# A change to a kernel

A Trainium2 kernel in raw Bass. Each change is traced through the code before it is run; then its result is given, and at the end why.

## The inputs

From the reference program:

~~~python
D_MODEL = 1024
BATCH = 1
SEQ = 512
DEPTH = 2
N_HEADS = 4
HEAD_DIM = 64
BR_WIDTH = N_HEADS * HEAD_DIM
N_BRANCH = 5
N_MEM = 256
ROPE_THETA = 10000.0
EPS = 1e-6
Q_BLOCK = 128
DSA_TOPK_MAX = 256
IDX_HEADS = 4
IDX_DIM = 32
KV_LATENT = 128
NSA_KV_DIM = 64
CMP_LEN = 32
CMP_STRIDE = 16
CMP_HIDDEN = 128
SLC_BLOCK = 64
SLC_TOPN = 16
WINDOW = 512
FORCE_SCORE = 1e4
N_IN = sum(n for _, n in IN_LAYOUT)
GRID_W = 64
CTX_LEN = 256
CONV_DIM = 512
CONV_WIDTH = 31
MLSTM_HEADS = 4
MLSTM_QK = 64
MLSTM_V = 128
MLSTM_CHUNK = 64
AB_SIZES = (CONV_DIM, CONV_DIM, MLSTM_HEADS * MLSTM_QK, MLSTM_HEADS * MLSTM_QK,
            MLSTM_HEADS * MLSTM_V, MLSTM_HEADS * MLSTM_V, 4 * MLSTM_HEADS)
AB_IN = sum(AB_SIZES)
AB_OUT = CONV_DIM + MLSTM_HEADS * MLSTM_V
MLA_HEADS = 16
MLA_Q_LORA = 512
MLA_KV_LORA = 256
MLA_NOPE = 64
MLA_ROPE = 32
MLA_V = 64
MLA_QK = MLA_NOPE + MLA_ROPE
MLA_IN = MLA_Q_LORA + MLA_KV_LORA + MLA_ROPE
ROPE_BASE = 10000.0
ATTN_BLOCK = 128
FFN_DIM = 2816
def setup_inputs(seed=0):
    out = dict(first_inputs(seed))
    for name, value in second_inputs(seed + 1).items():
        if name != "x":
            out[name + "_2"] = value
    return out
def setup_inputs(seed=0):
    import zlib
    import numpy as np
    out = dict(_drawn_inputs(seed))
    spreads = {}
    factors = {'norm_g': 3.399,
     'kv_norm': 8.0,
     'nsa_pe_k': 8.0,
     'nsa_pe_v': 3.702,
     'mem_norm': 8.0,
     'final_norm': 2.674,
     'ab_conv_b_2': 8.0,
     'ab_ln_g_2': 3.483,
     'ab_ln_b_2': 8.0,
     'ab_head_gain_2': 4.635,
     'mla_q_norm_2': 8.0,
     'mla_kv_norm_2': 7.474,
     'mla_q_gain_2': 8.0,
     'mla_k_gain_2': 8.0,
     'ffn_conv_b_2': 8.0}
    for name, (base, spread) in spreads.items():
        noise = np.random.default_rng([zlib.crc32(name.encode()), seed]).standard_normal(out[name].shape)
        drawn = base * np.exp(spread * noise) if base else spread * noise
        out[name] = jnp.asarray(drawn.astype(out[name].dtype))
    for name, factor in factors.items():
        out[name] = (out[name] * factor).astype(out[name].dtype)
    return out
~~~

## The kernel

This version passes the check below. Parts that the changes do not touch are left out, as marked.

~~~python
# ... lines 1 to 6 stand in the diff
F32 = mybir.dt.float32
F32R = mybir.dt.float32r
I32 = mybir.dt.int32
ALU = mybir.AluOpType
ACT = mybir.ActivationFunctionType
AX_X = mybir.AxisListType.X
P = 128
BANK = 512
# ... lines 15 to 17 left out
D_MODEL, SEQ, DEPTH, N_MEM, CTX = 1024, 512, 2, 256, 256
HEADS, HD = 4, 64
# ... lines 20 to 23 left out
CMP_LEN, CMP_STRIDE, CMP_HIDDEN = 32, 16, 128
N_CMP = (SEQ - CMP_LEN) // CMP_STRIDE + 1
TOPK = min(256, SEQ // 4)
CONV_DIM, CONV_WIDTH = 512, 31
# ... lines 28 to 32 left out
KT = D_MODEL // P
QT = SEQ // P
TOK = CTX + SEQ
SCALE = HD ** -0.5
# ... lines 37 to 52 left out
class Pack:
# ... lines 54 to 56 left out
        at = self.n
# ... lines 58 to 64 left out
    def param(self, name, idx, lead=0):
# ... lines 66 to 68 left out
        return self.add(idx.shape[1], (name, lead, full))
    def fill(self, inputs):
        out = np.zeros((P, self.n), np.float32)
        for at, n, what in self.parts:
            if isinstance(what, tuple):
                name, lead, idx = what
                a = inputs[name]
                a = a[lead] if lead is not None else a
# ... lines 77 to 81 left out
NRAW = 5
ROW, APART = 512, 256
NSPLIT = 3
AHEAD = 2
def rows_of(n, first=0):
    return first + np.arange(n * P).reshape(n, P)
# ... lines 88 to 101 left out
    def up(self, eng, key=None, by=1):
# ... lines 103 to 116 left out
        self.g, self.n, self.i, self.owner, self.place, self.before = g, n, 0, {}, {}, {}
# ... lines 118 to 120 left out
        self.place[key], self.before[key], self.owner[i] = i, self.owner.get(i), freed
    def free(self, key):
        before = self.before[key]
# ... lines 124 to 138 left out
class Graph:
    def __init__(self, nc, ctx, known):
# ... lines 141 to 152 left out
        self.owner, self.place = [None] * 8, {}
        self.top, self.tile_names, self.t_turn = 0, {}, 0
        self.turned, self.probs, self.cols, self.sigs = Slots(self, 4), Slots(self, 2), Slots(self, 3), Slots(self, 2)
# ... lines 156 to 206 left out
    def turned_at(self, key):
        return self.t.turned[self.turned.place[key]]
    def claim(self, key, i, n=1):
        prior = {self.owner[b] for b in range(i, i + n)} - {None}
        self.place[key] = i
# ... lines 212 to 218 left out
    def bank(self, key, n=1):
        return self.banks(self.place[key], n)
    def wide(self, key, lo=0, hi=None, m=P):
# ... lines 222 to 230 left out
class Weights:
    def __init__(self, g):
        self.g = g
        self.raw = [g.sb(f"weights_loaded{i}", [P, SLOT]) for i in range(NRAW)]
        self.high = [g.sb(f"weights_high{i}", [P, SLOT], None, F32R) for i in range(NSPLIT)]
        self.low = [g.sb(f"weights_low{i}", [P, SLOT], None, F32R) for i in range(NSPLIT)]
        self.chunks, self.pieces, self.splits, self.turn = [], [], [], {}
        self.freed, self.of, self.rounded, self.upto, self.lows = {}, {}, 0, {}, 0
    def loaded(self, c):
        if self.g.known is None:
# ... lines 241 to 247 stand in the diff
        assert size <= SLOT
        if not self.chunks or self.chunks[-1][0] + size > SLOT or self.chunks[-1][1] != split:
            if split:
                self.turn[len(self.chunks)] = len(self.splits)
                self.splits.append(len(self.chunks))
            self.chunks.append([0, split])
        c = len(self.chunks) - 1
        at = self.chunks[c][0]
# ... lines 256 to 261 stand in the diff
            for m in g.after(g.pe, g.event("weights_low").at(c)):
                g.pe.wait_ge(*m)
            return Split(part(self.high[s]), part(self.low[s])), c
        for m in g.after(g.pe, self.loaded(c)):
            g.pe.wait_ge(*m)
        return part(self.raw[c % NRAW]), c
# ... lines 268 to 270 left out
        signal, key = self.freed[c]
        return self.g.event(signal).at(key)
    def round(self, key, ahead=AHEAD):
        g, act = self.g, self.g.act
        upto = min(self.of[key] + ahead, len(self.chunks) - 1)
        while self.rounded <= upto:
            c = self.rounded
            self.rounded += 1
            size, split = self.chunks[c]
            if not split:
                continue
            t = self.turn[c]
            free = [self.use_done(self.splits[t - NSPLIT])] if t >= NSPLIT else []
            for m in g.after(act, self.loaded(c), *free):
                act.wait_ge(*m)
            act.copy(self.high[t % NSPLIT][:, 0:size], self.raw[c % NRAW][:, 0:size]).then_inc(
                *g.event("weights_high").up(act, c))
    def note(self, name):
        self.upto[name] = self.rounded
    def low_parts(self, name):
        g, pool = self.g, self.g.pool
        upto = len(self.chunks) if name is None else self.upto[name]
        while self.lows < len(self.splits) and self.splits[self.lows] < upto:
            t, c = self.lows, self.splits[self.lows]
            self.lows += 1
            size, s, raw = self.chunks[c][0], t % NSPLIT, self.raw[c % NRAW]
            free = [self.use_done(self.splits[t - NSPLIT])] if t >= NSPLIT else []
            for m in g.after(pool, g.event("weights_high").at(c), *free):
                pool.wait_ge(*m)
            pool.tensor_tensor(self.low[s][:, 0:size], raw[:, 0:size], self.high[s][:, 0:size],
                               ALU.subtract).then_inc(*g.event("weights_low").up(pool, c))
    def load(self, dram):
        g, sp = self.g, self.g.sp
        for c, (size, _) in enumerate(self.chunks):
# ... lines 305 to 310 left out
            sp.dma_start(self.raw[c % NRAW][:, 0:size], dram[c, :, 0:size]).then_inc(
                *g.event(f"weights_in_slot{c % NRAW}").up(sp, c, 16))
    def fill(self, inputs):
        out = np.zeros((len(self.chunks), P, SLOT), np.float32)
        for c, at, name, lead, rows, cols in self.pieces:
            a = inputs[name]
            for i in lead:
                a = a[i]
            out[c, :, at:at + rows.shape[0] * len(cols)] = (
                a[rows][:, :, cols].transpose(1, 0, 2).reshape(P, -1))
        return out
class Tall:
    def __init__(self, g, key, name, lead, nk, cols, split):
        self.g, self.half = g, (nk + 1) // 2
        whole = nk * len(cols) <= SLOT
        cuts = ((0, nk),) if whole else ((0, self.half), (self.half, nk))
        self.half = nk if whole else self.half
        self.parts = [g.weights.piece(key, name, lead, rows_of(hi - lo, lo * P), cols, split)
# ... lines 329 to 335 left out
    def __init__(self, key, x, nk, lo, hi, gain, out, sq, dim, shift=None, func=ACT.Identity, rounded=None,
                 added=False):
        self.added = added
        self.key, self.x, self.nk, self.lo, self.hi, self.gain = key, x, nk, lo, hi, gain
# ... lines 340 to 369 left out
def sums_tensor(g, n, turn):
    pe, S = g.pe, g.event
    i = g.claim(("sum", n.key), turn.next(n.nb), n.nb)
    last = n.nk - 1
    for lo in range(0, n.n, BANK):
        hi = min(lo + BANK, n.n)
        for k in (0, last) if n.added else range(n.nk):
            ready = S("squares_added").at((n.key, last - 1)) if n.added and k == 0 else S("squared").at((n.key, k))
            for m in g.after(pe, ready):
                pe.wait_ge(*m)
            done = mm(g, g.banks(i, n.nb)[:, lo:hi], g.ones, n.sq[:, k, lo:hi], k == 0, k == last)
# ... lines 381 to 415 left out
    o, part = n.rounded[k % 2][:, 0:n.n], n.out[:, k, n.lo:n.hi]
# ... lines 417 to 423 left out
def apply_vector(g, *norms):
    steps = [(n, k) for k in range(norms[0].nk) for n in norms]
    split = isinstance(norms[0].out, Split)
    for i, (n, k) in enumerate(steps):
        scaled_vector(g, n, k)
        if split and i:
# ... lines 430 to 436 stand in the diff
            for m in g.after(act, S("normed").at((n.key, k))):
                act.wait_ge(*m)
            if isinstance(n.out, Split):
                o, high = n.rounded[k % 2][:, 0:n.n], n.out[:, k, n.lo:n.hi].high
                if n.shift is None:
                    act.copy(high, o).then_inc(*S("normed_high").up(act, (n.key, k)))
                else:
                    act.activation(high, o, n.func, bias=n.shift(k)).then_inc(*S("normed_high").up(act, (n.key, k)))
            else:
# ... lines 446 to 452 stand in the diff
    return g.event("normed" if n.shift is None else "shifted").at((n.key, k))
def project(g, key, turn, cols, lead, x, name="w_in", nk=KT, first=0, spans=((0, SEQ),), when=(), each=None):
    pe = g.pe
    w, c = g.weights.piece(key, name, lead, rows_of(nk, first), cols, split=isinstance(x, Split))
# ... lines 457 to 459 left out
    for s, (lo, hi) in enumerate(spans):
        for k in range(nk):
            for m in g.after(pe, *(each[k:k + 1] if each else ())):
                pe.wait_ge(*m)
            done = mm(g, g.banks(i + s)[0:len(cols), 0:hi - lo], w[:, k, :], x[:, k, lo:hi], k == 0,
# ... lines 465 to 467 left out
def values_tensor(g, key, turn, cols, lead, x, ntile=QT, name="w_in", nk=KT, when=()):
    pe, n = g.pe, len(cols)
    w = Tall(g, key, name, lead, nk, cols, isinstance(x, Split))
# ... lines 471 to 480 left out
def copy_scalar(g, key, out, src, scale=None, when=()):
# ... lines 482 to 488 left out
def copy_vector(g, key, out, src, when=()):
# ... lines 490 to 497 left out
def pair_scalar(g, key, out, scale=1.0):
    act = g.act
    for part, o in head_halves(out):
# ... lines 501 to 504 left out
def pair_vector(g, key, out, scale=1.0):
    dve = g.dve
    for part, o in head_halves(out):
# ... lines 508 to 535 left out
    for part, o in head_halves(out):
# ... lines 537 to 563 left out
        for part, src in ((c1, t.ang), (c2, t.red), (c3, t.red)):
# ... lines 565 to 594 left out
def ada_tensor(g, l, n, turn):
    pe, S = g.pe, g.event
    per = BANK // P
    if n > 0:
        before = ("ada", l, n - 1)
# ... lines 600 to 610 left out
    key = ("ada", l, n)
    i = g.claim(key, turn.next(1))
    for part in range(ADA_PARTS):
# ... lines 614 to 630 left out
    key = ("ada", l, n)
    for part in range(ADA_PARTS):
# ... lines 633 to 636 left out
def ada_vector(g, l, n):
# ... lines 638 to 641 left out
    key, per = ("ada_columns", l, n), BANK // P
# ... lines 643 to 646 left out
    dve.scalar_tensor_tensor(
        g.t.mods[l][:, n * per:(n + 1) * per, :], g.bank(key)[:, 0:2 * per].rearrange("p (j s) -> p j s", s=2),
        1.0 if n // 2 in (1, 4) else 0.0, bias, ALU.add, ALU.add).then_inc(*S("drained").up(dve, key))
def gate_tensor(g, l, b, d, turn):
    key = ("merge_gate", l, b, d)
# ... lines 652 to 656 left out
def gate_scalar(g, l, b, d):
    act, S = g.act, g.event
    key = ("merge_gate", l, b, d)
# ... lines 660 to 662 left out
    act.activation(g.t.sig[g.sigs.place[key]][:, :], g.bank(key), ACT.Tanh, scale=0.5).then_inc(
# ... lines 664 to 670 left out
def product_vector(g, l, b, d):
    dve, S = g.dve, g.event
    key, first = ("merge_product", l, b, d), b == BRANCH_ORDER[0]
    s = g.t.sig[g.sigs.place["merge_gate", l, b, d]]
# ... lines 675 to 688 left out
def queue_last(g, eng, l):
    items = g.later[g.who[id(eng)]].items
    for d in range(KT):
        items += [("gate", l, BRANCH_ORDER[-1], d), ("product", l, BRANCH_ORDER[-1], d)]
        items += [("split", l, d - 1)] if d else []
    items.append(("split", l, KT - 1))
def queue_fox(g, eng, l):
    g.later[g.who[id(eng)]].items += [("fox", l, k) for k in range(FOX_STEPS)]
def queue_mem(g, eng, l, b):
    queue_merge(g, eng, l, b)
    items = g.later[g.who[id(eng)]].items
    at = len(items) - 2 * KT
    for k, place in enumerate(MEM_PLACES):
        items.insert(at + place + k, ("mem", l, k))
def fill_tensor(g, n=1):
    for kind, *at in g.later["tensor"].take(n):
        if kind == "ada":
            ada_tensor(g, *at, g.spare)
        elif kind == "fox":
            fox_step_tensor(g, *at, g.spare)
        elif kind == "mem":
            mem_step_tensor(g, *at, g.spare)
        elif kind == "gate":
            gate_tensor(g, *at, g.spare)
        elif kind == "product":
            product_tensor(g, *at, g.spare)
def fill_scalar(g, n=1):
    for kind, *at in g.later["scalar"].take(n):
        if kind == "ada":
            ada_scalar(g, *at)
        elif kind == "fox":
            fox_step_scalar(g, *at)
        elif kind == "mem":
            mem_step_scalar(g, *at)
        elif kind == "gate":
            gate_scalar(g, *at)
        elif kind == "split":
            split_scalar(g, *at)
        else:
            product_scalar(g, *at)
def fill_vector(g, n=1):
    for kind, *at in g.later["vector"].take(n):
        if kind == "ada":
            ada_vector(g, *at)
        elif kind == "fox":
            fox_step_vector(g, *at)
        elif kind == "mem":
            mem_step_vector(g, *at)
        elif kind == "split":
            split_vector(g, *at)
        elif kind == "product":
            product_vector(g, *at)
def left(g, eng):
    return len(g.later[g.who[id(eng)]].items)
# ... lines 743 to 749 stand in the diff
        for t in range(QT):
# ... lines 751 to 757 stand in the diff
                    for m in g.after(pe, normed(g, norm, kk)):
                        pe.wait_ge(*m)
                    done = mm(g, g.banks(first + t)[:, 0:len(cols)], g.t.h[:, kk, t * P:(t + 1) * P],
                              w[:, k, :], kk == 0, kk == KT - 1)
                if part == KT // per - 1:
                    done.then_inc(*S("projected").up(pe, ("z", l, n, t)))
# ... lines 764 to 769 stand in the diff
    act, S = g.act, g.event
# ... lines 771 to 776 stand in the diff
            z = g.t.gate[:, 2 * n:2 * n + nb, t * BR:(t + 1) * BR]
            zp = g.bank(key)[:, 0:nb * BR].rearrange("p (b c) -> p b c", b=nb)
# ... lines 779 to 789 left out
                act.activation(g.t.mix[:, t, :], g.bank(key)[:, BR:BR + 3 * HEADS], ACT.Tanh,
                               scale=0.5).then_inc(*S("mix_tanh").up(act, (l, t)))
# ... lines 792 to 797 stand in the diff
            z = g.t.gate[:, 2 * n:2 * n + nb, t * BR:(t + 1) * BR]
            zp = g.bank(key)[:, 0:nb * BR].rearrange("p (b c) -> p b c", b=nb)
# ... lines 800 to 810 left out
    def __init__(self, key, keys, mask, keep, qt, which=None):
        self.key, self.heads, self.keys, self.mask, self.keep, self.qt = key, HEADS, keys, mask, keep, qt
        self.which, self.nb, self.w = which, (keys + P - 1) // P, min(P, keys)
def probs_of(g, u):
    return g.t.probs[g.probs.place[u.key]]
def cols_of(g, u):
    return g.t.cols[g.cols.place[u.key]]
def softmax_tensor(g, units, q, keys_of, value_of, ready, extra=None, o_bank=5, opening=None):
    pe, S = g.pe, g.event
    def start(u):
        g.probs.take(u.key, ("turned_out", (u.key, u.heads - 1)))
        g.cols.take(u.key, ("drained", ("out", u.key)))
    def logits(u, h):
        i = g.claim(("logits", u.key, h), h % 2)
        out, at = g.banks(i)[:, 0:u.keys], slice(u.qt * P, (u.qt + 1) * P)
# ... lines 826 to 851 left out
    for i in range(len(units) + 1):
        u = units[i] if i < len(units) else None
        before = units[i - 1] if i else None
# ... lines 855 to 860 left out
        fill_tensor(g)
# ... lines 862 to 874 left out
        fill_tensor(g)
# ... lines 876 to 879 left out
    act, S, key = g.act, g.event, (u.key, h)
# ... lines 881 to 886 left out
    dve, S, key = g.dve, g.event, (u.key, h)
# ... lines 888 to 904 left out
        before = units[i - 1] if i else None
# ... lines 906 to 948 left out
        before = units[i - 1] if i else None
# ... lines 950 to 987 left out
    key = ("turn_branch", l, b)
# ... lines 989 to 997 left out
    key = ("turn_branch", l, b)
# ... lines 999 to 1006 left out
    h, key = g.t.h, lambda *a: ("dsa", l) + a
# ... lines 1008 to 1048 left out
    key = lambda *a: ("dsa", l) + a
# ... lines 1050 to 1077 left out
    key = lambda *a: ("dsa", l) + a
# ... lines 1079 to 1124 left out
    key, h = lambda *a: ("fox", l) + a, g.t.h
# ... lines 1126 to 1134 left out
    key = lambda *a: ("fox", l) + a
# ... lines 1136 to 1156 left out
    key = lambda *a: ("fox", l) + a
# ... lines 1158 to 1187 left out
    at = 2 * HEADS
# ... lines 1189 to 1194 left out
    key = lambda *a: ("fox", l) + a
# ... lines 1196 to 1203 left out
def sb_tensor(g, l, turn, opening):
    pe, S, t, h = g.pe, g.event, g.t.sb, g.t.h
    key = lambda *a: ("sb", l) + a
# ... lines 1207 to 1213 stand in the diff
    def scores(hd):
        j = hd // 2
# ... lines 1216 to 1245 left out
    fill_tensor(g)
    for hd in range(HEADS):
        if hd + 1 < HEADS:
            scores(hd + 1)
        fill_tensor(g)
        weights(hd)
        fill_tensor(g)
        weigh(hd)
def sb_scalar(g, l, opening):
    act, S, t = g.act, g.event, g.t.sb
    key = lambda *a: ("sb", l) + a
    for j in range(2):
# ... lines 1258 to 1264 stand in the diff
    def logs(hd):
        wt = t.wt[hd % 2]
# ... lines 1267 to 1281 left out
    fill_scalar(g)
    for hd in range(HEADS):
        if hd + 1 < HEADS:
            logs(hd + 1)
        fill_scalar(g)
        weights(hd)
        fill_scalar(g)
def sb_vector(g, l):
    dve, S, t = g.dve, g.event, g.t.sb
# ... lines 1291 to 1297 stand in the diff
        for b in range(QT):
            k = key("z", hd, b)
# ... lines 1300 to 1327 left out
    fill_vector(g)
    for hd in range(HEADS):
# ... lines 1330 to 1332 left out
        fill_vector(g, 2)
# ... lines 1334 to 1338 left out
        at = slice(i * N_CMP, (i + 1) * N_CMP)
# ... lines 1340 to 1343 left out
def compress_tensor(g, l, which, turn):
    pe, S, t = g.pe, g.event, g.t.nsa
    key = ("nsa", l, "compress", which)
    rows = ((2 * np.arange(CMP_LEN // 2)[:, None] + np.arange(P)[None, :] // HD) * HD
            + np.arange(P)[None, :] % HD)
    half = CMP_LEN // 4
    pieces = [g.weights.piece((key, lo), "nsa_wc1_" + which, (l,), rows[lo:lo + half], np.arange(CMP_HIDDEN))
# ... lines 1351 to 1362 left out
    key = ("nsa", l, "compress", which)
# ... lines 1364 to 1381 left out
def nsa_tensor(g, l, turn, opening):
    pe, S, t, h = g.pe, g.event, g.t.nsa, g.t.h
    key = lambda *a: ("nsa", l) + a
# ... lines 1385 to 1397 left out
    for which in "kv":
        compress_tensor(g, l, which, turn)
        cols = np.tile(np.arange(HD), 2) if which == "k" else np.arange(HD)
# ... lines 1401 to 1421 left out
    key = lambda *a: ("nsa", l) + a
# ... lines 1423 to 1441 left out
    key = lambda *a: ("nsa", l) + a
# ... lines 1443 to 1484 left out
    key = lambda *a: ("mem", l) + a
# ... lines 1486 to 1498 left out
    key = lambda *a: ("mem", l) + a
# ... lines 1500 to 1522 left out
    key = lambda *a: ("mem", l) + a
# ... lines 1524 to 1536 left out
    key = lambda *a: ("mem", l) + a
# ... lines 1538 to 1565 left out
def merge_out_scalar(g, l):
    act, S, n, last = g.act, g.event, next_norm(g, l), l == DEPTH - 1
    act.preload_act_table_set("natural_log_exp_and_others")
    for d in range(KT):
        if last and d < KT // 2:
# ... lines 1571 to 1575 left out
        if last and d == 5:
# ... lines 1577 to 1581 left out
        key = ("merge_out", l, d)
# ... lines 1583 to 1599 left out
def first_norm(g, l):
    return Norm(("norm", l), g.t.x, KT, 0, SEQ, lambda k: g.small.norm_g[l][k], g.t.h, g.t.merged, D_MODEL,
# ... lines 1602 to 1609 left out
def first_tensor(g):
# ... lines 1611 to 1613 left out
    g.spare = Turn(*FIRST_FILL)
    for l in range(DEPTH):
# ... lines 1616 to 1624 stand in the diff
                turn_branch_tensor(g, l, b, g.spare)
                queue_branch(g, pe, l, b)
            {2: sb_tensor, 0: dsa_tensor, 1: fox_tensor, 3: nsa_tensor, 4: mem_tensor}[b](g, l, turn, opening)
            g.reach(pe, ("closed", l, i))
        fill_tensor(g, 3)
        turn_branch_tensor(g, l, 4, g.spare)
        queue_last(g, pe, l)
        fill_tensor(g, left(g, pe))
        wide = Turn(0, 8)
        merge_out_tensor(g, l, wide)
# ... lines 1635 to 1637 left out
def first_scalar(g):
# ... lines 1639 to 1649 left out
    for l in range(DEPTH):
        queue_ada(g, act, l)
# ... lines 1652 to 1659 stand in the diff
        gates_scalar(g, l)
        g.reach(act, ("gates", l))
# ... lines 1662 to 1672 left out
        fill_scalar(g, 3)
# ... lines 1674 to 1683 left out
        fill_scalar(g, left(g, act))
# ... lines 1685 to 1691 left out
def first_vector(g):
# ... lines 1693 to 1699 left out
    for l in range(DEPTH):
# ... lines 1701 to 1706 left out
        fill_vector(g)
# ... lines 1708 to 1720 left out
        fill_vector(g, 3)
        queue_last(g, dve, l)
        fill_vector(g, left(g, dve))
# ... lines 1724 to 1737 left out
PAD = (CONV_WIDTH - 1) // 2
# ... lines 1739 to 1754 left out
def project_wide(g, key, turn, cols, name, lead, x, spans, each, nk=KT):
# ... lines 1756 to 1765 left out
def project_group(g, key, keys, turn, cols, name, lead, x, spans, each, per=2):
# ... lines 1767 to 1771 left out
    for part in range(KT // per):
# ... lines 1773 to 1795 left out
    for side, x, at, n, sq, rounded in sides[0 if with_ctx else 1:]:
        out.append(Norm((name, l, side), x, KT, 0, n, lambda k, side=side: mod(g, l, scale, k, side),
                        room.h2[:, :, at:at + n], sq, D_MODEL, rounded=rounded, added=added,
                        shift=lambda k, side=side: mod(g, l, shift, k, side)))
# ... lines 1800 to 1821 left out
def residual_vector(g, key, l, which, d, with_ctx=True):
# ... lines 1823 to 1836 left out
def conformer_tensor(g, l, norms, turn):
    pe, S, t = g.pe, g.event, g.t
    key = lambda *a: ("ab",) + a
# ... lines 1840 to 1850 left out
    i = g.claim(key("cols"), turn.next(2), 2)
# ... lines 1852 to 1855 left out
    done.then_inc(*S("projected").up(pe, key("cols")))
    half = SLOT // BANK
    for c in range(2):
# ... lines 1859 to 1861 left out
        for part in range(KT // half):
            w, ch = g.weights.piece(key("v_part", c, part), "ab_w_in_2", (0,), rows_of(half, part * half * P),
                                    AB_COL["v"], split=True)
# ... lines 1865 to 1880 left out
def conformer_scalar(g, l):
    act, S, t = g.act, g.event, g.t
    key = lambda *a: ("ab",) + a
    def gated(c):
# ... lines 1885 to 1890 left out
        act.activation(t.sig2[c % 2][:, :], g.wide(k), ACT.Sigmoid).then_inc(*S("drained").up(act, k))
        if c:
            g.weights.round(key("a", c))
    def taken(name, j):
        k = key(name, j)
        g.weights.round(k)
        if name == "q":
            for i in range(2):
# ... lines 1899 to 1901 left out
                act.copy(t.ml_q[half, 2 * j + i, :], g.wide(k)[half, :]).then_inc(*S("drained").up(act, k))
        elif name == "k":
            copy_scalar(g, k, t.ml_k[:, j, :], g.wide(k), scale=ML_QK ** -0.5)
        else:
            for m in g.after(act, S("projected").at(k)):
                act.wait_ge(*m)
            act.activation(t.mixed[:, 4 + j, :], g.wide(k), ACT.Sigmoid).then_inc(*S("drained").up(act, k))
# ... lines 1909 to 1921 left out
    for c, one, two in AB_ORDER:
        taken(*one)
        taken(*two)
        if c == 0:
            for m in g.after(act, S("forget").at("rows")):
# ... lines 1927 to 1934 left out
    copy_scalar(g, key("cols"), t.ml_cols[:, :, :].rearrange("p t c -> p (t c)"), g.bank(key("cols"), 2)[:, 0:TOK])
    for c in range(2):
        for part in range(KT // (SLOT // BANK)):
            g.weights.round(key("v_part", c, part))
        for n in range(3):
            k = key("v", 3 * c + n)
            copy_scalar(g, k, t.ml_v[:, 3 * c + n, :, 0:ML_V], g.bank(k).rearrange("p (h d) -> p h d", h=HEADS))
# ... lines 1942 to 1948 stand in the diff
    if j0 == 0 and c != LATE_CONV:
        before = ([S("drained").at(("conv", c - 1))] if c else [S("drained").at(k) for k in g.conv_before])
        for m in g.after(dve, *before):
            dve.wait_ge(*m)
    for j in range(j0, min(j0 + n, CONV_WIDTH)):
        for lo, size, at in ((0, CTX, 0), (CTX, SEQ, LAT0 - PAD)):
            if c == LATE_CONV:
                acc = t.mixed[:, c, lo:lo + size]
            else:
                acc = g.banks(6, 2)[:, BANK - CTX + lo:BANK - CTX + lo + size]
            last = j == CONV_WIDTH - 1 and lo
            for m in g.after(dve):
                dve.wait_ge(*m)
            if j == 0:
                dve.tensor_scalar(acc, t.up[:, c, at:at + size], cw[:, 0:1], g.small.conv_b[c], ALU.mult,
                                  ALU.add).then_inc(*S("convolved").up(dve))
            else:
                dve.scalar_tensor_tensor(acc, t.up[:, c, at + j:at + j + size], cw[:, j:j + 1], acc, ALU.mult,
                                         ALU.add).then_inc(*S("convolved").up(dve, c if last else None))
def conformer_vector(g, l):
    dve, S, t = g.dve, g.event, g.t
    key = lambda *a: ("ab",) + a
    groups = iter([(c, j) for c in range(LATE_CONV) for j in range(0, CONV_WIDTH, TAPS)])
    def taps(n):
        for _ in range(n):
            conv_vector(g, *next(groups))
    def gated(c):
# ... lines 1976 to 1978 left out
        dve.tensor_tensor(t.up[:, c, PAD:PAD + CTX], g.wide(k, 0, CTX), s[:, 0:CTX], ALU.mult).then_inc(
# ... lines 1980 to 1982 left out
        dve.tensor_tensor(t.up[:, c, LAT0:LAT0 + SEQ], g.wide(k, CTX, TOK), s[:, CTX:TOK], ALU.mult).then_inc(
# ... lines 1984 to 2001 left out
    dve.tensor_scalar(pre[:, :], g.wide(key("gates")), g.small.gate_bias, None, ALU.add).then_inc(
# ... lines 2003 to 2025 left out
    dve.tensor_tensor(t.ml_rows[:, :], b[:, :], cmx[:, :], ALU.subtract).then_inc(*S("forget").up(dve, "rows"))
# ... lines 2027 to 2033 left out
    conv_vector(g, LATE_CONV, 0, EARLY_TAPS)
# ... lines 2035 to 2044 left out
ML_TODO = [(d, h) for h in range(HEADS) for d in range(2)]
def seen_by(d, kb):
    if d == 0:
        return [(kb + 1, TT)] if kb + 1 < TT else []
    if kb < CT:
        return ([(0, kb)] if kb else []) + [(CT, TT)]
    return [(CT, kb)] if kb > CT else []
def ranges_of(d, kb):
    ranges = sorted(seen_by(d, kb) + [(kb, kb + 1)])
# ... lines 2054 to 2067 left out
def mlstm_tensor(g):
    pe, S, t = g.pe, g.event, g.t
    key = lambda *a: ("ml",) + a
    def rows_of_head(n):
        d, h = ML_TODO[n]
        r = 32 * d + h
        one = g.ident[0:64, r:r + 1]
        sel = bass.AP(tensor=one.tensor, offset=one.offset, ap=[[one.ap[0][0], 64], [0, P]])
        g.claim(key("rows", n), 0, 2)
        for lo, hi in BOTH:
            done = mm(g, g.wide(key("rows", n), lo, hi), sel, t.ml_rows[0:64, lo:hi], True, True)
        done.then_inc(*S("projected").up(pe, key("rows", n)))
    def scores(n):
        d, h = ML_TODO[n]
        for kb in range(TT):
            k = key("scores", n, kb)
            g.claim(k, 2 + 2 * (kb % 2), 2)
            for a, b in ranges_of(d, kb):
                for lo, hi in BOTH:
                    x0, x1 = max(a * P, lo), min(b * P, hi)
                    if x0 < x1:
                        done = mm(g, g.wide(k, x0, x1), t.ml_k[:, h // 2, kb * P:(kb + 1) * P], t.ml_q[:, h, x0:x1],
                                  True, True)
            done.then_inc(*S("projected").up(pe, k))
    def read(n):
# ... lines 2093 to 2097 left out
        for q in range(TT):
            kbs = [kb for kb in range(TT) if kb == q or any(a <= q < b for a, b in seen_by(d, kb))]
            for kb in kbs:
                done = mm(g, g.psum[:, ml_place(q):ml_place(q) + ML_V + 1], w[:, kb, q * P:(q + 1) * P],
                          t.ml_v[:, kb, h, :], kb == kbs[0], kb == kbs[-1])
        done.then_inc(*S("projected").up(pe, k))
    def mean():
        g.claim(key("mean"), 0, 2)
        for lo, hi in BOTH:
            for c in range(4):
                for m in g.after(pe, S("convolved").at(LATE_CONV)):
                    pe.wait_ge(*m)
                done = mm(g, g.wide(key("mean"), lo, hi), g.ones, t.mixed[:, c, lo:hi], c == 0, c == 3)
        done.then_inc(*S("projected").up(pe, key("mean")))
    def turned(h, bank):
# ... lines 2113 to 2116 left out
        for q in range(TT):
            done = pe.transpose(g.wide(k, q * P, (q + 1) * P), t.ml_out[:, q, h * ML_V:(h + 1) * ML_V], g.ident)
# ... lines 2119 to 2128 stand in the diff
    read(last - 1)
    turned(0, 2)
# ... lines 2131 to 2134 left out
def mlstm_scalar(g):
    act, S, t = g.act, g.event, g.t
    key = lambda *a: ("ml",) + a
    def exponentials(n):
        d, h = ML_TODO[n]
        w, rd, k = t.ml_weights[n % 3], t.ml_diag[n % 2], key("rows", n)
        freed = [S("projected").at(key("read", n - 3))] if n >= 3 else []
        for kb in range(TT):
            u = t.ml_cols[:, kb, 32 * d + h:32 * d + h + 1]
            for m in g.after(act, S("ml_diag").at(n), *freed):
                act.wait_ge(*m)
            act.activation(w[:, kb, kb * P:(kb + 1) * P], rd[:, kb, :], ACT.Exp, bias=u).then_inc(
                *S("drained").up(act, k))
            for a, b in seen_by(d, kb):
                for m in g.after(act):
                    act.wait_ge(*m)
                act.activation(w[:, kb, a * P:b * P], g.wide(k, a * P, b * P), ACT.Exp, bias=u).then_inc(
# ... lines 2152 to 2162 left out
    last, ln = len(ML_TODO), layer_norm(g)
    for n in range(last + 1):
        if n < last:
# ... lines 2166 to 2171 left out
    squares(last - 1)
    root(HEADS - 1)
    root_scalar(g, ln)
    apply_scalar(g, ln)
# ... lines 2176 to 2202 left out
def mlstm_vector(g):
    dve, S, t = g.dve, g.event, g.t
    key = lambda *a: ("ml",) + a
    def diagonal(n):
        d = ML_TODO[n][0]
        mask = g.c.ml_mask[d]
        mask6 = bass.AP(tensor=mask.tensor, offset=mask.offset, ap=[[mask.ap[0][0], P], [0, TT], [1, P]])
        freed = [S("drained").at(key("rows", n - 2))] if n >= 2 else []
        for m in g.after(dve, S("projected").at(key("rows", n)), *freed):
# ... lines 2212 to 2218 stand in the diff
        for kb in range(TT):
            k = key("scores", n, kb)
            ranges = ranges_of(d, kb)
            for a, b in ranges:
                for m in g.after(dve, S("projected").at(k), S("drained").at(key("rows", n))):
# ... lines 2224 to 2232 stand in the diff
        w = ML_V + 1
        o2 = g.banks(6, 2).rearrange("p (b c) -> p b c", b=2)
# ... lines 2235 to 2271 left out
    def gained(h):
        k = key("turned", h)
        for m in g.after(dve, S("projected").at(k)):
            dve.wait_ge(*m)
        dve.scalar_tensor_tensor(t.mixed[:, HEADS + h, :], g.wide(k), g.small.head_gain[h],
# ... lines 2277 to 2289 stand in the diff
            normalized(ended)
    for c in range(4):
        for m in g.after(dve, S("projected").at(key("mean"))):
            dve.wait_ge(*m)
        dve.scalar_tensor_tensor(t.mixed[:, c, :], g.wide(key("mean")), -1.0 / CONV_DIM, t.mixed[:, c, :], ALU.mult,
                                 ALU.add).then_inc(*S("drained").up(dve, key("mean")))
    squares_vector(g, ln, [])
    read(last - 1)
# ... lines 2298 to 2315 left out
    norms = ffn_norms(g, l)
# ... lines 2317 to 2346 left out
def latents_tensor(g, l, norms, turn):
    pe, S, t = g.pe, g.event, g.t
    each = modulated(g, norms)
    nq, nk = mla_norms(g)
# ... lines 2351 to 2353 left out
    for key, _ in LATENTS:
        g.claim(key, turn.next(2), 2)
    for part in range(KT // 2):
        w, c = g.weights.piece(("mla_first", part), "mla_w_in_2", (0,), rows_of(2, part * 2 * P), LATENT_COLS, split=True)
        for k in range(2):
            kk = part * 2 + k
            for key, at in LATENTS:
                for lo, hi in BOTH:
                    for m in g.after(pe, each(lo, kk)):
                        pe.wait_ge(*m)
                    done = mm(g, g.wide(key, lo, hi), w[:, k, at:at + P], t.mla.h2[:, kk, lo:hi], kk == 0, kk == KT - 1)
# ... lines 2365 to 2384 left out
    nq, nk = mla_norms(g)
# ... lines 2386 to 2405 left out
    nq, nk = mla_norms(g)
# ... lines 2407 to 2447 left out
    nq, nk = mla_norms(g)
# ... lines 2449 to 2474 left out
    nq, nk = mla_norms(g)
    turn = 0
# ... lines 2477 to 2512 left out
def up_vector(g):
    dve, S, t = g.dve, g.event, g.t
    nq, nk = mla_norms(g)
    def spread(x, inner):
        return bass.AP(tensor=x.tensor, offset=x.offset, ap=[list(d) for d in x.ap] + [[0, inner]])
    def finish_keys(c):
# ... lines 2519 to 2525 left out
        for n in range(TT):
# ... lines 2527 to 2531 left out
            kb = t.kr[:, n, :]
# ... lines 2533 to 2535 left out
    turn = 0
# ... lines 2537 to 2583 left out
def heads_tensor(g):
    pe, S, t = g.pe, g.event, g.t
    turn = Turn(4, 3)
    def to_features(h, step):
        which, tiles = TURNS[step]
        key = ("features", h, step)
# ... lines 2590 to 2599 left out
        key = ("mla_scores", n)
# ... lines 2601 to 2607 left out
    def turned(n):
        for part in range(2):
# ... lines 2610 to 2613 left out
            for b in range(3):
                kb = 3 * part + b
# ... lines 2616 to 2618 left out
        key = ("mla_out", s)
        g.claim(key, 7)
        for kb in range(TT):
# ... lines 2622 to 2653 left out
        key = ("features", h, step)
# ... lines 2655 to 2662 left out
        c, i, key = t.mla_cols[n // 2 % 4], n % 2, ("mla_scores", n)
# ... lines 2664 to 2675 left out
        key = ("mla_turned", n, 0)
# ... lines 2677 to 2700 left out
        c, i, key = t.mla_cols[n // 2 % 4], n % 2, ("mla_scores", n)
# ... lines 2702 to 2715 left out
        key = ("mla_turned", n, 1)
# ... lines 2717 to 2723 left out
        key = ("mla_out", s)
# ... lines 2725 to 2753 left out
        key = ("mla_w_out", d)
# ... lines 2755 to 2763 left out
    S, norms = g.event, ffn_norms(g, l)
# ... lines 2765 to 2788 left out
def ffn_in_scalar(g, l, with_ctx):
    act, S, t = g.act, g.event, g.t
    n = TOK + GAP if with_ctx else SEQ
    for f in range(FT):
# ... lines 2793 to 2796 left out
        if with_ctx:
            for m in g.after(act, S("projected").at(k), S("zeroed").at(("ffn", l)), *freed):
                act.wait_ge(*m)
            act.copy(r[:, 1:1 + CTX], g.wide(k, 0, CTX)).then_inc(*S("ffn_row").up(act))
        for m in g.after(act, S("projected").at(k), S("zeroed").at(("ffn", l)), *freed):
            act.wait_ge(*m)
        act.copy(r[:, 1 + CTX + GAP:1 + TOK + GAP], g.wide(k, CTX, TOK)).then_inc(*S("ffn_row").up(act, (l, f)))
# ... lines 2804 to 2818 left out
def ffn_in_vector(g, l, with_ctx):
# ... lines 2820 to 2823 left out
    for f in range(FT):
# ... lines 2825 to 2838 left out
        dve.tensor_tensor(a, g.wide(v, lo0, TOK), a, ALU.mult).then_inc(*S("drained").up(dve, v))
# ... lines 2840 to 2855 left out
def ffn_out_tensor(g, l, with_ctx):
    pe, S, t = g.pe, g.event, g.t
    for side, lo, hi in ffn_sides(with_ctx):
        n = hi - lo
        out = lambda d: ("ffn_out", l, side, d)
        last = []
# ... lines 2862 to 2890 left out
    steps, norms = ffn_steps(with_ctx), {n.key[2]: n for n in (mla_modulations(g) if with_ctx else [])}
# ... lines 2892 to 2915 left out
    steps, norms = ffn_steps(with_ctx), {n.key[2]: n for n in (mla_modulations(g) if with_ctx else [])}
# ... lines 2917 to 2943 left out
    turn = Turn(0, 8)
    norms = modulations(g, 0, "ab", g.t.ab, 0, 1)
# ... lines 2946 to 2954 left out
    turn = Turn(0, 8)
    norms = mla_modulations(g)
# ... lines 2957 to 2965 left out
    turn = Turn(0, 8)
    norms = ffn_norms(g, l)
# ... lines 2968 to 2978 left out
    apply_scalar(g, context_norm(g), latent_norm(g), rounds=group_parts("ab_first"))
# ... lines 2980 to 3038 left out
def pack_constants():
    common, first = Pack("common"), Pack("first")
    at = {}
# ... lines 3042 to 3071 left out
    rows = [c for h in range(HEADS) for c in (mine(h) * (r == 0) / SCALE, mine(h) * (r == 1) * 1.0)]
# ... lines 3073 to 3105 left out
        at[n] = second.param(n, four, 0)
    at["mla_kv_norm_2"] = second.param("mla_kv_norm_2", four[:, 0:2], 0)
    for n in ("mla_q_gain_2", "mla_k_gain_2"):
        at[n] = second.param(n, np.where(p < MLA_NOPE, p, -1), 0)
# ... lines 3110 to 3152 left out
    out, at = {}, 0
# ... lines 3154 to 3181 left out
        t.cols = [sb(f"softmax_cols{i}", [P, 16], s1) for i in range(3)]
# ... lines 3183 to 3233 left out
        room.part = [g.pair(f"act{i}", [P, SEQ], st) for i in range(NPART)]
# ... lines 3235 to 3331 left out
    common, first, second, at = pack_constants()
# ... lines 3333 to 3343 left out
        g.weights = Weights(g)
# ... lines 3345 to 3378 left out
~~~

## The check

Each version is built for the chip and then run in the instruction-level simulator with its race detector on. The run must end, and the outputs must be finite and agree with the reference within bounds. A version can fail by a data race, a semaphore race, a deadlock, NaN or inf, wrong values, a read of memory that it has not written, or a refusal by the build. The simulator fills memory that was never written with NaN and refuses most reads of bytes that still belong to an earlier tile.

## Change 1, to the kernel above

~~~diff
--- before.py
+++ after.py
@@ -1,6 +1,5 @@
 from collections import namedtuple
 from contextlib import ExitStack
-import itertools
 import numpy as np
 import concourse.bass as bass
 from concourse import mybir
@@ -241,7 +240,8 @@
             return self.g.unknown, 1
         return self.g.event(f"weights_in_slot{c % NRAW}").sem("sync"), 16 * (c // NRAW + 1)
     def piece(self, key, name, lead, rows, cols, split=False):
-        g = self.g
+        return self.there(self.ordered(key, name, lead, rows, cols, split))
+    def ordered(self, key, name, lead, rows, cols, split=False):
         rows, cols = np.asarray(rows), np.asarray(cols)
         nk, n = rows.shape[0], len(cols)
         size = nk * n
@@ -256,6 +256,9 @@
         self.chunks[c][0] += size
         self.pieces.append((c, at, name, lead, rows, cols))
         self.of.setdefault(key, c)
+        return c, at, size, nk, split
+    def there(self, place):
+        g, (c, at, size, nk, split) = self.g, place
         part = lambda t: t[:, at:at + size].rearrange("p (k n) -> p k n", k=nk)
         if split:
             s = self.turn[c] % NSPLIT
@@ -430,7 +433,7 @@
             low_vector(g, *steps[i - 1])
     if split:
         low_vector(g, *steps[-1])
-def apply_scalar(g, *norms, rounds=()):
+def apply_scalar(g, *norms, rounds=(), ahead=AHEAD):
     act, S = g.act, g.event
     for k in range(norms[0].nk):
         for n in norms:
@@ -446,7 +449,7 @@
                 o = n.out[:, k, n.lo:n.hi]
                 act.activation(o, o, n.func, bias=n.shift(k)).then_inc(*S("shifted").up(act, (n.key, k)))
         if k % 2 and k // 2 < len(rounds):
-            g.weights.round(rounds[k // 2])
+            g.weights.round(rounds[k // 2], ahead)
 def normed(g, n, k):
     if isinstance(n.out, Split):
         return g.event("normed_low").at((n.key, k))
@@ -743,7 +746,10 @@
 Z_COLS = (np.concatenate([COL["dsa_z"], COL["fox_z"]]), np.concatenate([COL["sb_z"], COL["nsa_z"]]),
           np.concatenate([COL["mem_z"], COL["nsa_g"], COL["idx_w"]]))
 Z_PER = 2
-def gates_tensor(g, l, norm, turn):
+def first_gates(g, l):
+    return [g.weights.ordered(("z_part", l, 0, part), "w_in", (l,), rows_of(Z_PER, part * Z_PER * P), Z_COLS[0],
+                              split=True) for part in range(NSPLIT)]
+def gates_tensor(g, l, norm, turn, early):
     pe, S, per = g.pe, g.event, Z_PER
     for n, cols in enumerate(Z_COLS):
         first = turn.next(QT)
@@ -751,7 +757,11 @@
             g.claim(("z", l, n, t), first + t)
         for part in range(KT // per):
             key = ("z", l, n, part)
-            w, c = g.weights.piece(("z_part", l, n, part), "w_in", (l,), rows_of(per, part * per * P), cols, split=True)
+            if n == 0 and part < NSPLIT:
+                w, c = g.weights.there(early[part])
+            else:
+                w, c = g.weights.piece(("z_part", l, n, part), "w_in", (l,), rows_of(per, part * per * P), cols,
+                                       split=True)
             for t in range(QT):
                 for k in range(per):
                     kk = part * per + k
@@ -764,6 +774,8 @@
             if part < KT // per - 1:
                 done.then_inc(*S("projected").up(pe, ("z_part", l, n, part)))
                 g.weights.used(c, "projected", ("z_part", l, n, part))
+                if n == part == 1:
+                    fill_tensor(g)
             else:
                 g.weights.used(c, "projected", ("z", l, n, QT - 1))
 def gates_scalar(g, l):
@@ -771,6 +783,8 @@
     for n in range(len(Z_COLS)):
         for part in range(KT // Z_PER):
             g.weights.round(("z_part", l, n, part))
+            if n == part == 1:
+                fill_scalar(g)
         for t in range(QT):
             nb = 2 if n < 2 else 1
             key = ("z", l, n, t)
@@ -792,6 +806,8 @@
 def gates_vector(g, l):
     dve, S = g.dve, g.event
     for n in range(len(Z_COLS)):
+        if n == 1:
+            fill_vector(g)
         for t in range(QT):
             nb = 2 if n < 2 else 1
             key = ("z", l, n, t)
@@ -1207,7 +1223,8 @@
     for j in range(2):
         for n in "qk":
             project(g, key(n, j), turn, COL["sb_" + n][j * P:(j + 1) * P], (l,), h)
-        fill_tensor(g)
+        if j == 0:
+            fill_tensor(g)
     values_tensor(g, key("v"), turn, COL["sb_v"], (l,), h)
     ready = [S("zeroed").at("queries"), S("drained").at(key("v"))]
     ready += [S("drained").at(key(n, j)) for n in "qk" for j in range(2)]
@@ -1258,7 +1275,8 @@
         g.weights.round(key("q", j))
         pair_scalar(g, key("q", j), pair_of(t.q, j), SCALE)
         g.weights.round(key("k", j))
-        fill_scalar(g)
+        if j == 0:
+            fill_scalar(g)
     g.weights.round(key("v"))
     copy_scalar(g, key("v"), t.v[:, :, :].rearrange("p t c -> p (t c)"), g.bank(key("v"), 2))
     act.preload_act_table_set("natural_log_exp_and_others")
@@ -1291,7 +1309,8 @@
     key = lambda *a: ("sb", l) + a
     for j in range(2):
         pair_vector(g, key("k", j), t.k[:, j, :])
-        fill_vector(g)
+        if j == 0:
+            fill_vector(g)
     def negated(hd):
         lk, wt = t.lk[hd % 2], t.wt[hd % 2]
         before = [S("weighed").at(key(hd - 2))] if hd > 1 else []
@@ -1616,9 +1635,10 @@
         queue_ada(g, pe, l)
         wide, turn = Turn(0, 8), Turn(*FIRST_MAIN)
         n = first_norm(g, l)
+        early = first_gates(g, l)
         sums_tensor(g, n, wide)
         fill_tensor(g)
-        gates_tensor(g, l, n, wide)
+        gates_tensor(g, l, n, wide, early)
         g.reach(pe, ("gates", l))
         for i, b in enumerate(BRANCH_ORDER):
             def opening(b=BRANCH_ORDER[i - 1]):
@@ -1652,8 +1672,9 @@
         n = first_norm(g, l)
         if not n.added:
             squares_scalar(g, n, [])
+        g.weights.round(("z_part", l, 0, 0 if l else NSPLIT - 1), 0)
         root_scalar(g, n)
-        apply_scalar(g, n, rounds=[("z_part", l, 0, part) for part in range(KT // Z_PER)])
+        apply_scalar(g, n, rounds=[("z_part", l, 0, part) for part in (1, 2, 2, 3)], ahead=0)
         fill_scalar(g)
         if l:
             act.dma_start(g.dram.x_kept, g.t.x[:, :, :]).then_inc(*S("x_kept").up(act, 0, 16))
@@ -1942,7 +1963,7 @@
     taken("o", 2)
     taken("o", 3)
     convolved(2)
-LATE_CONV, TAPS, EARLY_TAPS = 3, 4, 12
+LATE_CONV, TAPS, EARLY_TAPS, START_TAPS, STEP_TAPS = 3, 4, 4, 6, 3
 def conv_vector(g, c, j0, n=TAPS):
     dve, S, t = g.dve, g.event, g.t
     cw = g.small.conv_w[c]
@@ -2119,10 +2140,12 @@
         done.then_inc(*S("projected").up(pe, k))
     last = len(ML_TODO)
     for n in range(last + 1):
-        if n < last:
+        if n < last and n != 1:
             rows_of_head(n)
         if n >= 1:
             scores(n - 1)
+        if n == 1:
+            rows_of_head(n)
         if n >= 2:
             read(n - 2)
     mean()
@@ -2212,7 +2235,6 @@
             dve.wait_ge(*m)
         dve.tensor_tensor(t.ml_diag[n % 2][:, :, :], g.wide(key("rows", n)).rearrange("p (t c) -> p t c", t=TT),
                           mask6, ALU.add).then_inc(*S("ml_diag").up(dve, n))
-    late = iter(range(EARLY_TAPS, CONV_WIDTH))
     def scores(n):
         d, h = ML_TODO[n]
         w = t.ml_weights[n % 3]
@@ -2224,9 +2246,6 @@
                     dve.wait_ge(*m)
                 dve.tensor_tensor(w[:, kb, a * P:b * P], g.wide(k, a * P, b * P), w[:, kb, a * P:b * P],
                                   ALU.mult).then_inc(*S("drained").up(dve, k))
-            if kb in (1, 2, 3):
-                for j in itertools.islice(late, 1):
-                    conv_vector(g, LATE_CONV, j, 1)
     def read(n):
         d, h = ML_TODO[n]
         k, den = key("read", n), t.ml_den
@@ -2277,13 +2296,19 @@
                                  t.mixed[:, HEADS + h, :], ALU.mult, ALU.mult).then_inc(*S("drained").up(dve, k))
     last, ln = len(ML_TODO), layer_norm(g)
     for n in range(last + 1):
-        if n < last:
+        if n < last and n != 1:
             diagonal(n)
         ended = ML_TODO[n - 4][1] if n >= 4 and ML_TODO[n - 4][0] == 0 else None
+        if n == 0:
+            conv_vector(g, LATE_CONV, EARLY_TAPS, START_TAPS)
         if n >= 1:
             scores(n - 1)
+        if n == 1:
+            diagonal(n)
         if ended is not None:
             mean(ended)
+        if 1 <= n < last:
+            conv_vector(g, LATE_CONV, EARLY_TAPS + START_TAPS + STEP_TAPS * (n - 1), STEP_TAPS)
         if n >= 2:
             read(n - 2)
         if ended is not None:
~~~

### Trace

1. Hunks in order.
 - `import itertools` is dropped.
 - `piece` becomes `ordered` (registers chunk and place) plus `there` (waits and views).
 - `apply_scalar` gains `ahead`, passed to `round`.
 - `first_gates` registers z parts 0..2 of group 0. `gates_tensor` takes them as `early` and gains one `fill_tensor` after part 1 of group 1.
 - `gates_scalar` fills at `n == part == 1`; `gates_vector` fills at the start of group 1.
 - The three sb functions lose the fill of j = 1.
 - `first_tensor` calls `first_gates` before `sums_tensor`. `first_scalar` rounds part 2 (l = 0) or part 0 (l = 1) before `root_scalar`, then parts 1, 2, 2, 3 with ahead 0.
 - `EARLY_TAPS` goes from 12 to 4, with `START_TAPS` 6 and `STEP_TAPS` 3.
 - For mLSTM n = 1, rows and diagonal move behind scores 0. The late taps leave `scores` for the outer loop.

2. `ordered` / `there`. `ordered` returns `c, at, size, nk, split`, and `there` unpacks exactly these. The slot is `self.turn[c] % NSPLIT`, fixed at registration. The wait `g.event("weights_low").at(c)` is now placed at the point of use, in `gates_tensor`, just before the first matmul that reads the slot. `self.of.setdefault(key, c)` still runs before any scalar `round`, because `round` reads the finished chunk list. Names resolve; each z part is registered once, since the `else` takes only the other parts.

3. Chunk order at l = 0. Before: A.. (the ada chunks), z0, z1, z2, z3. Now: z0, z1, z2, A.., z3. PE still consumes A first, in the `fill_tensor` between sums and gates. Could PE wait for an A chunk whose raw slot only PE could free? Raw slots are c % 5, so A's third chunk (index 5) takes slot 0 from z0. The raw bytes of a split chunk are read by `act.copy` (high) and by `pool.tensor_tensor` (low), never by PE. A slot released at `weights_low` is therefore safe. The release lines in `load` are left out, so which event they name is not visible. If they name `weights_low`, z0..z2 depend on ACT's `round(("z_part", 0, 0, 2), 0)`, which stands ahead of `root_scalar` and has t = 0, 1, 2, so no `use_done` wait. Nothing there waits for PE's fill.

4. The same at l = 1. z0's split has t ≥ 3, so its round waits for the split three earlier, a merge_out chunk that PE consumes before this sums. Then k = 3 rounds z2, k = 5 nothing, k = 7 z3. z1 and z2 wait for earlier merge_out uses only. An A chunk landing on z0's or z1's raw slot waits for those rounds, which need earlier merge_out uses only. There is no circle.

5. z3 at k = 7 waits for `use_done` of z0, so ACT stands until PE has used z0. PE must finish the fill, claim all four z banks, and see normed_low 0 and 1. ACT's `normed_high` for k = 7 is issued ahead of the round, so VectorE is not held. The old code made the same wait earlier: `round(z1, 2)` at k = 3 reached z3. ACT's fill came after it, so in the passing version the group-0 claims cannot have needed the ada row bank drained.

6. The new PE fill inside group 1. Question: does the spare bank coincide with a z(1, t) bank still accumulating? That claim would wait for a drain that needs later PE matmuls. `Turn` and `FIRST_FILL` are left out. `wide = Turn(0, 8)` gives sums one bank and z group 0 four. From step 5, group 0 does not hold the ada bank, which fits banks 1..4; the next four cannot start at 5 within 8, which fits 0..3. The logits use banks 0 and 1 while fills run, so bank 0 is an unlikely spare. That leaves the spare among 5..7, clear of group 1. Group 2 then takes 4..7 and waits for drains that ACT and VectorE have already issued by their fills.

7. Fill order across engines. PE: z(1,0), z(1,1), ada item 1. ACT: drains of z(0, t), rounds to part 1, fill. VectorE: drains of z(0, t), fill, drains of z(1, t). PE needs z(0, t) drained to claim 0..3, and both drain those first. ACT waits at the fill for PE's ada item, and PE's fill stands before z(1,2). VectorE's ada item depends on nothing beyond PE's same item. Each sb function loses one fill for the one gained, so the queues stay aligned.

8. ACT rounding around the fill. By group 0 part 3 with ahead 2, z(1,0) waits for z(0,1) and z(1,1) for z(0,2). At group 1 part 1 the two chunks ahead are ada chunks and are skipped. By part 2, z(1,2), z(1,3) and z(2,0) wait for z(0,3), z(1,0) and z(1,1), all ahead of PE's z(1,2). These close.

9. merge_out of l = 0. If its rounds use the default ahead of 2, they now reach z0 and z1 of l = 1 instead of unsplit ada chunks. They wait for the third- and second-last merge_out uses, the ring pattern of the steps before. Pool's `low_parts` follows `weights_high` in split order. Its call sites are left out, yet nothing printed places a PE-dependent wait ahead of it.

10. Late convolution taps. Conformer does 0..3. mLSTM n = 0 starts at 4 with 6 taps: 4..9. n = 1 starts at 10 for 3: 10..12. n = 4 is 19..21. n = 7 starts at 28: 28..30. All 31 are done once, in order, and j = 30 on the second span raises `convolved` at LATE_CONV, which PE's `mean()` waits for. The old late taps also ran to n = 7 (19 taps, three per score pass), so `t.up` lives as long. Tap-to-tap read-after-write keeps `g.after(dve)`, which the Trainium skill's VectorE warning about missing same-engine waits calls for. The accumulator is `t.mixed`, so banks 6 and 7 are untouched.

11. mLSTM swap at n = 1. PE: rows 0, scores 0, rows 1, scores 1. VectorE: diagonal 0, taps, scores 0, diagonal 1. Scores 0 needs `drained` of rows 0, given by ACT's exponentials 0, which need only ml_diag 0. PE's alternating banks 2 and 4 need VectorE's products, which are not behind diagonal 1 any more. Rows 1 claims banks 0 and 1 after rows 0 drains. n = 0, 2 and 7 keep the usual order, and n = 8 runs scores 7 and no rows. Every key is claimed once.

12. `itertools` has no remaining printed use; `iter` is the builtin.

13. Weighing. No fault was reached. The riskiest new access is the early registration of z0..z2 ahead of PE's fill, a possible deadlock over raw slots; the round before `root_scalar` closes it, provided `load` frees split chunks at `weights_low`. The mid-gates spare bank comes next. The forecast is a pass, with deadlock as the main alternative.

Verdict before the run: it passes the check (chance of passing: 83 in 100).

### Result

The version passed the check. It also gave the right result on a Trainium2 chip.

## Why change 1 passed

A near version deadlocked:

~~~text
DeadlockException: Deadlock detected!
simulate(): machine quiescent with 53 timeline(s) still parked — deadlock:
  core 0 I-21143: parked on SemWait { wait: SyncWait { sync_type: semaphore, id: 106, ant_name: Some("projected_tensor"), wait_mode: sem_ge_imm, wait_value: Some(459), wait_reg: None }, receive_overhead_ns: 7 }
  core 0 I-27058: parked on SemWait { wait: SyncWait { sync_type: semaphore, id: 168, ant_name: Some("ml_diag_vector"), wait_mode: sem_ge_imm, wait_value: Some(2), wait_reg: None }, receive_overhead_ns: 8 }
[cut]
~~~

From that version to this one:

~~~diff
--- before.py
+++ after.py
@@ -2297,5 +2297,5 @@
     last, ln = len(ML_TODO), layer_norm(g)
     for n in range(last + 1):
-        if n < last:
+        if n < last and n != 1:
             diagonal(n)
         ended = ML_TODO[n - 4][1] if n >= 4 and ML_TODO[n - 4][0] == 0 else None
@@ -2304,4 +2304,6 @@
         if n >= 1:
             scores(n - 1)
+        if n == 1:
+            diagonal(n)
         if ended is not None:
             mean(ended)
~~~

The easiest place to break is the mLSTM start. PE now issues `scores(0)` before `rows_of_head(1)`. For each `kb`, `g.claim(k, 2 + 2 * (kb % 2), 2)` takes one of two bank pairs, so `kb` 2 needs the pair of `kb` 0 back. VectorE gives it back through the products in its own `scores(0)`.

In the near version VectorE still ran `diagonal(1)` ahead of `scores(0)`. `diagonal(1)` waits for `S("projected").at(key("rows", n))`, which PE raises only after all of `scores(0)`. PE could not pass the third claim without VectorE's products, and VectorE could not reach them.

The message fits. I-21143, parked on `projected_tensor` at 459, is likely `diagonal(1)`. I-27058, parked on `ml_diag_vector` at 2, is likely ACT's `exponentials(1)`, since `diagonal(1)` makes the second increment. PE's own wait is not in the printed part.

This version changes VectorE's guard to `if n < last and n != 1:` and puts `if n == 1: diagonal(n)` after `scores(n - 1)`, which mirrors PE. VectorE's `scores(0)` then needs only PE's score matmuls and the drain of rows 0, which ACT gives after `ml_diag` 0.

The deciding rule comes from the code: a wait may not stand on a queue ahead of the work that its own producer needs.

The trace in hindsight. The forecast was right. Step 11 decided it: it found that the products "are not behind diagonal 1 any more", which is the near version's fault. One part of it is false: "PE: rows 0, scores 0, rows 1, scores 1". At n = 2 PE issues rows 2 before scores 1, so the order is rows 0, scores 0, rows 1, rows 2, scores 1. The closure stands, because rows 2 needs only the drain of rows 1.

Step 13 ranked early chunk registration as riskiest, while the near run broke at the mLSTM start. Steps 3, 4, 6, 7, 8 and 9 rested on left-out lines: the release in `load`, the spare banks, the ada chunks and the merge_out rounds. The pass settles that none of these deadlocks here, without confirming the guessed banks or release event.

To carry over. When one engine's issue order is swapped around a loop that reuses a few PSUM bank pairs, check that each engine draining those banks does not first wait for something the swap moved behind the loop.
